# A change to a kernel

A Trainium2 kernel in raw Bass. Each change is traced through the code before it is run; then its result is given, and at the end why.

## The inputs

From the reference program:

~~~python
D_MODEL = 1024
BATCH = 1
SEQ = 1024
DEPTH = 1
DEC_BATCH = 8
DEC_SEQ = 1
PAST_LEN = 256
PAGE_SIZE = 128
HEAD_DIM = 64
DIL_PAIRS = ((128, 1), (512, 4), (2048, 16))
N_DIL = 3
H_G = D_MODEL // 256
N_A_HEADS = N_DIL * H_G
H_B = D_MODEL // 128
A_W = N_A_HEADS * HEAD_DIM
B_W = H_B * HEAD_DIM
N_IN = 3 * A_W + 3 * B_W + 2 * D_MODEL
BLK = 128
Q_BLK = 128
ALIBI_MAX = 8.0
SB_BIAS_INIT = -6.0
N_GROUPS = 4
E_PER = 8
N_EXPERTS = N_GROUPS * E_PER
TOP_K = 2
D_EXPERT = D_MODEL // 2
PLE_DIM = 256
EPS = 1e-6
kernel_name = 'dilated_stickbreak_hmoe_decoder_step'
_drawn_inputs = setup_inputs
def setup_inputs(seed: int = 0) -> dict:
    key = jax.random.key(seed)
    ks = iter(jax.random.split(key, 40))
    nrm = lambda shape, scale: jax.random.normal(next(ks), shape, jnp.float32) * scale
    gain = lambda shape: 1.0 + nrm(shape, 0.02)
    n_pages = PAST_LEN // PAGE_SIZE
    used = DEC_BATCH * n_pages
    n_pool = used + max(1, used // 4)
    page_table = jax.random.permutation(next(ks), n_pool)[:used].reshape(DEC_BATCH, n_pages).astype(jnp.int32)
    return {
        'x_prompt': nrm((BATCH, SEQ, D_MODEL), 1.0),
        'x_sample': nrm((DEC_BATCH, DEC_SEQ, D_MODEL), 1.0),
        'cache_win1': nrm((DEPTH, DEC_BATCH, min(DIL_PAIRS[0][0], PAST_LEN), 2, H_G, HEAD_DIM), 1.0),
        'cache_win2': nrm((DEPTH, DEC_BATCH, min(DIL_PAIRS[1][0], PAST_LEN), 2, H_G, HEAD_DIM), 1.0),
        'cache_win3': nrm((DEPTH, DEC_BATCH, min(DIL_PAIRS[2][0], PAST_LEN), 2, H_G, HEAD_DIM), 1.0),
        'cache_sb': nrm((DEPTH, n_pool, PAGE_SIZE, 2, H_B, HEAD_DIM), 1.0),
        'page_table': page_table,
        'p_prompt': nrm((DEPTH, BATCH, SEQ, PLE_DIM), 1.0),
        'p_sample': nrm((DEPTH, DEC_BATCH, DEC_SEQ, PLE_DIM), 1.0),
        'g_mix': gain((DEPTH, D_MODEL)),
        'w_in': nrm((DEPTH, D_MODEL, N_IN), D_MODEL ** -0.5),
        'w_oa': nrm((DEPTH, H_G * HEAD_DIM, D_MODEL), (H_G * HEAD_DIM) ** -0.5),
        'w_ob': nrm((DEPTH, B_W, D_MODEL), B_W ** -0.5),
        'b_sb': SB_BIAS_INIT + nrm((DEPTH, H_B), 0.5),
        'w_out': nrm((DEPTH, D_MODEL, D_MODEL), D_MODEL ** -0.5),
        'g_moe': gain((DEPTH, D_MODEL)),
        'w_rg': nrm((DEPTH, D_MODEL, N_GROUPS), D_MODEL ** -0.5),
        'b_rg': nrm((DEPTH, N_GROUPS), 0.01),
        'w_re': nrm((DEPTH, D_MODEL, N_GROUPS * E_PER), D_MODEL ** -0.5),
        'b_re': nrm((DEPTH, N_GROUPS * E_PER), 0.01),
        'w_up': nrm((DEPTH, N_EXPERTS, D_MODEL, D_EXPERT), D_MODEL ** -0.5),
        'w_gate': nrm((DEPTH, N_EXPERTS, D_MODEL, D_EXPERT), D_MODEL ** -0.5),
        'w_down': nrm((DEPTH, N_EXPERTS, D_EXPERT, D_MODEL), D_EXPERT ** -0.5),
        'g_ple': gain((DEPTH, D_MODEL)),
        'w_pg': nrm((DEPTH, D_MODEL, D_MODEL), D_MODEL ** -0.5),
        'w_pp': nrm((DEPTH, PLE_DIM, D_MODEL), PLE_DIM ** -0.5),
        'g_final': gain((D_MODEL,)),
    }
def setup_inputs(seed=0):
    import zlib
    import numpy as np
    out = dict(_drawn_inputs(seed))
    spreads = {}
    factors = {'g_mix': 2.838,
     'b_sb': 2.972,
     'b_rg': 24.183,
     'b_re': 13.815,
     'g_ple': 59.159,
     'g_final': 7.838,
     'cache_sb': 8.0,
     'g_moe': 3.97}
    for name, (base, spread) in spreads.items():
        noise = np.random.default_rng([zlib.crc32(name.encode()), seed]).standard_normal(out[name].shape)
        drawn = base * np.exp(spread * noise) if base else spread * noise
        out[name] = __import__('jax').numpy.asarray(drawn.astype(out[name].dtype))
    for name, factor in factors.items():
        out[name] = (out[name] * factor).astype(out[name].dtype)
    return out
~~~

## The kernel

This version passes the check below. Parts that the changes do not touch are left out, as marked.

~~~python
from contextlib import ExitStack
import concourse.bass as bass
from concourse import mybir
F32 = mybir.dt.float32
F32R = mybir.dt.float32r
I32 = mybir.dt.int32
ALU = mybir.AluOpType
ACT = mybir.ActivationFunctionType
AX = mybir.AxisListType.X
P = 128
D = 1024
KD = D // P
SEQ = 1024
DEC = 8
NT = SEQ + DEC
QT = SEQ // P
TT = QT + 1
# ... lines 18 to 42 left out
HALVES = [slice(0, KD // 2), slice(KD // 2, KD)]
NEG = -1.0e30
QUADS, QUAD = 4, 32
# ... lines 46 to 48 left out
def need(eng, sem, value):
    if not isinstance(value, int) or value > 0:
        eng.wait_ge(sem, value)
# ... lines 52 to 69 left out
class Ahead:
    def __init__(self, g, hold, sem):
# ... lines 72 to 74 left out
        HALF = 2 * DEC * GW
# ... lines 76 to 110 left out
def norm_and_project(nc, g, x_of):
    ctx = ExitStack()
    with ctx:
        sb = lambda n, s, d=F32: ctx.enter_context(nc.sbuf_tensor(n, s, d))
        sem = lambda n: ctx.enter_context(nc.semaphore(n))
# ... lines 116 to 142 left out
        gm_in, table, ssq, mean, root, inv, scaled, turned = map(sem, (
# ... lines 144 to 217 left out
        def _(pe):
            def turn(it, b, kept):
                pe.wait_ge(zc_full, it * 2 * NSPLIT + (b + 1) * NSPLIT)
                for n, (t0, m) in enumerate(GROUPS if kept else ()):
                    need(pe, zk_full, it * 4 + (2 * b + n - 1 - 4 * QUERIES))
                    for t in range(t0, t0 + m):
                        last = pe.transpose(tp[n][:, t - t0, :], zc[:, b, t * P:(t + 1) * P], ident[:, :])
                    last.then_inc(tp_full, 1)
                need(pe, tail_read, it * 2 + (b - 1))
                if not (final(it) and b == 1):
                    pe.wait_ge(zc_full, it * 2 * NSPLIT + (b + 1) * NSPLIT + 1)
                pe.transpose(tail[b], zc[:, b, SEQ:NT], ident[:, :]).then_inc(tail_full, 1)
            def chunk_part(b, s, ks):
                t = slice(s * NS, (s + 1) * NS)
# ... lines 232 to 236 left out
            def token_turn(t):
# ... lines 238 to 242 left out
                last.then_inc(turned, 1)
# ... lines 244 to 259 left out
            def step(it, shift, kept):
                if first(it):
                    first_chunks()
                    turn(it, 0, kept)
                    return
                for b in range(2):
# ... lines 266 to 270 left out
                    if b == 1:
                        turn(it, 0, kept)
                    else:
                        turn(it - 1, 1, kept and not opens(it))
            each_pass(pe, step)
            turn(PASSES - 1, 1, True)
        @block.scalar
        def _(act):
# ... lines 279 to 285 left out
            def square(t):
                r = rows(t)
                act.wait_ge(x_in[t % R], 16 * (t // R + 1))
                need(act, ssq, t)
                act.activation(sq[0:r, :], xt[t % R][0:r, :], ACT.Square, accum_out=ss[0:r, t:t + 1]).then_inc(ssq, 1)
            def norm_root(t):
                r = rows(t)
                act.wait_ge(mean, t + 1)
                act.activation(rt[0:r, t:t + 1], rt[0:r, t:t + 1], ACT.Sqrt).then_inc(root, 1)
            act.wait_ge(table, 1)
            act.activation(rstd[:, 0:1], rt[:, 0:1], ACT.Sqrt).then_inc(table, 1)
            for t in range(2):
                square(t)
                norm_root(t)
            for t in range(TT):
                r = rows(t)
                if t + 2 < TT:
                    square(t + 2)
                    norm_root(t + 2)
                act.wait_ge(turned, t + 1)
# ... lines 306 to 329 left out
        def _(dve):
# ... lines 331 to 333 left out
            def norm_mean(t):
                r = rows(t)
                dve.wait_ge(ssq, t + 1)
                if t == 0:
                    dve.wait_ge(table, 2)
                dve.tensor_scalar(rt[0:r, t:t + 1], ss[0:r, t:t + 1], 1.0 / D, EPS, ALU.mult, ALU.add).then_inc(mean, 1)
            def norm_inv(t):
                r = rows(t)
                dve.wait_ge(root, t + 1)
                dve.reciprocal(rstd[0:r, t:t + 1], rt[0:r, t:t + 1]).then_inc(inv, 1)
            def normed(t):
                r = rows(t)
                dve.wait_ge(inv, t + 1)
                need(dve, turned, t - 1)
                dve.scalar_tensor_tensor(out=xn[t % 2][0:r, :], in0=xt[t % R][0:r, :], scalar=rstd[0:r, t:t + 1],
                                         in1=gm[0:r, :], op0=ALU.mult, op1=ALU.mult).then_inc(scaled, 1)
            def low(t):
                r, at = rows(t), slice(t * P, t * P + rows(t))
# ... lines 352 to 354 left out
            norm_mean(0)
            norm_inv(0)
            dve.wait_ge(gm_in, 16)
            for t in range(TT + 1):
                if t < TT:
                    normed(t)
                if t == 0:
                    norm_mean(1)
                    norm_inv(1)
                if t + 2 < TT:
                    norm_mean(t + 2)
                if t >= 1:
                    low(t - 1)
                if t + 2 < TT:
                    norm_inv(t + 2)
# ... lines 370 to 431 left out
def stick_and_gates(nc, g, c0):
    ctx = ExitStack()
    with ctx:
        sb = lambda n, s, d=F32: ctx.enter_context(nc.sbuf_tensor(n, s, d))
        sem = lambda n: ctx.enter_context(nc.semaphore(n))
        ps = lambda n, s: ctx.enter_context(nc.psum_tensor(n, s, F32))
# ... lines 438 to 441 left out
        AB, KB, HALF = 7, 4, 512
# ... lines 443 to 461 left out
        S = ps("s_S", [P, 2, HALF])
# ... lines 463 to 473 left out
        gwh_full, gwl_full, acc_full, gate_full = map(sem, ("s_wh_full", "s_wl_full", "s_acc_full", "s_gate_full"))
# ... lines 475 to 518 left out
        def _(sp):
# ... lines 520 to 532 left out
            for s in range(LAST + 1):
# ... lines 534 to 541 left out
                for c in range(CH):
                    if evict_at[c * NSPLIT + NSPLIT - 1] == s:
                        sp.wait_ge(gate_full, (c + 1) * NSPLIT)
                        sp.dma_start(gT[c0 + c, :, :], gate[:, c % 2, :]).then_inc(g_out[c % 2], 16)
        @block.tensor
        def _(pe):
            def scores(st, c):
# ... lines 549 to 552 left out
                for b in range(2):
                    h = slice(b * HD, (b + 1) * HD)
# ... lines 555 to 557 left out
            def turn(u):
                pe.wait_ge(a_full, u + 1)
                for n, (t0, m) in enumerate(turn_groups(unit(u)[2] + 1)):
                    if first[u] + n >= 2:
                        read, value = read_of(first[u] + n - 2)
                        pe.wait_ge(read, value)
                    for t in range(m):
                        last = pe.transpose(tp[(first[u] + n) % 2][:, t * P:(t + 1) * P],
                                            take[:, u % AB, (t0 + t) * P:(t0 + t + 1) * P], ident[:, :])
                    last.then_inc(tp_full, 1)
            def values(st):
# ... lines 569 to 573 left out
                for t in range(i + 1):
                    for b in range(2):
                        h = slice(b * HD, (b + 1) * HD)
                        last = pe.matmul(O[st % 2][h, 0:P], v[p_ % 2][:, t, h], aT[:, b, t * P:(t + 1) * P],
                                         start=(t == 0), stop=(t == i), skip_group_check=True)
                last.then_inc(o_full, 1)
            def gates(m0, m1):
                for m in range(m0, m1):
                    grp, x = divmod(m, M)
                    c, s = divmod(grp, NSPLIT)
                    t = slice(s * NS, (s + 1) * NS)
                    if x == 0:
                        pe.wait_ge(gwl_full, c + 1)
                        need(pe, gate_full, grp - 1)
                    kk, part = divmod(x, 3)
                    lhs = (gwl, gwh, gwh)[part]
                    rhs = (uh, ul, uh)[part]
                    last = pe.matmul(acc[grp % 2][:, 0:NS], lhs[:, c % 2, kk, :], rhs[:, kk, t], start=(x == 0),
                                     stop=(x == M - 1), skip_group_check=True)
                    if x == M - 1:
                        last.then_inc(acc_full, 1)
            for s in range(LAST + 1):
# ... lines 596 to 601 left out
                if live(s, TURN):
                    turn(s - TURN)
# ... lines 604 to 606 left out
        def _(act):
# ... lines 608 to 611 left out
            def evict(grp):
# ... lines 613 to 618 left out
                act.activation(gate[:, c % 2, s * NS:(s + 1) * NS], acc[grp % 2][:, 0:NS], ACT.Copy).then_inc(gate_full, 1)
            cut(0)
            act.preload_act_table_set("sigmoid_and_others")
            for s in range(LAST + 1):
# ... lines 623 to 630 left out
                if s < U and piece(s // 2, s % 2) > 0:
                    st, c = divmod(s, 2)
                    p_, n = st // QT, piece(st, c)
                    cols = slice(c * HALF, c * HALF + n)
                    if st % QT == 0 and c == 0:
                        act.wait_ge(minus_full, p_ + 1)
                    for b in range(2):
# ... lines 638 to 641 left out
                        act.activation(keep[:, u % KB, cols], S[:, b, 0:n], ACT.Sigmoid, scale=-SCALE,
# ... lines 643 to 645 left out
                        act.activation(take[:, u % AB, cols], S[:, b, 0:n], ACT.Sigmoid, scale=SCALE,
# ... lines 647 to 707 left out
def dilated(nc, g):
    ctx = ExitStack()
    with ctx:
        sb = lambda n, s, d=F32: ctx.enter_context(nc.sbuf_tensor("d_" + n, s, d))
        sem = lambda n: ctx.enter_context(nc.semaphore("d_" + n))
        ps = lambda n, s: ctx.enter_context(nc.psum_tensor("d_" + n, s, F32))
# ... lines 714 to 717 left out
        HALF = SEQ // 2
# ... lines 719 to 733 left out
        def queries(u):
            if u < QT:
                return slice(u * P, (u + 1) * P)
            half, r = divmod(u - QT, STRIDE)
            return slice(half * HALF + r, (half + 1) * HALF, STRIDE)
        def keys(u, x, m):
            if x == 0:
                return slice((u + 1 - m) * P, (u + 1) * P)
            return slice((u - QT) % STRIDE, m * HALF, STRIDE)
# ... lines 743 to 791 left out
        S = [[ps(f"S{n}{b}", [P, 512]) for b in range(2)] for n in range(2)]
# ... lines 793 to 882 left out
        def _(pool):
# ... lines 884 to 898 left out
            for kk in range(CB):
                pool.wait_ge(boh_full, kk + 1)
                pool.tensor_tensor(bol[:, kk, :], obT[:, kk, :], boh[:, kk, :], ALU.subtract).then_inc(bol_full, 1)
# ... lines 902 to 904 left out
        def _(pe):
            def scores(a):
# ... lines 907 to 909 left out
                for x, m in parts(u):
                    if u in (0, QT):
                        pe.wait_ge(qk_in[p_][x], 32)
                    for b in range(2):
                        h = slice(b * HD, (b + 1) * HD)
                        last = pe.matmul(S[a % 2][b][:, c:c + m * P], q[h, x, queries(u)], k[h, x, keys(u, x, m)],
                                         start=True, stop=True, skip_group_check=True)
# ... lines 917 to 919 left out
            def turn(a):
                p_, u = place(a)
                for b in range(2):
                    pe.wait_ge(p_full, 2 * a + b + 1)
                    need(pe, pT_full[b], a)
                    for t in range(width(u) // P):
                        c = START[u] + t * P
                        last = pe.transpose(tp[b][:, t * P:(t + 1) * P], row[:, b, c:c + P], ident[:, :])
                    last.then_inc(tp_full, 1)
# ... lines 929 to 943 left out
            def values(a, at_step):
# ... lines 945 to 956 left out
                for n, (x, t) in enumerate(tiles):
                    for b in range(2):
                        h = slice(b * HD, (b + 1) * HD)
                        last = pe.matmul(O[h, 0:P], v[:, x, t, h], pT[:, a % 2, b, n * P:(n + 1) * P],
                                         start=(n == 0), stop=(n == len(tiles) - 1), skip_group_check=True)
# ... lines 962 to 974 left out
            def other_part(s):
                for m in range(first_m[s], first_m[s] + plan[s]):
                    piece, x = divmod(m, M)
                    c, t = piece // NSPLIT, slice(piece % NSPLIT * NS, (piece % NSPLIT + 1) * NS)
                    kk, n = divmod(x, 3)
# ... lines 980 to 982 left out
                    if piece == 0 and n == 0:
                        pe.wait_ge(bol_full, kk + 1)
                    last = pe.matmul(yacc[:, 0:NS], (wol, woh, woh)[n][:, c % 2, kk, :], (boh, bol, boh)[n][:, kk, t],
                                     start=(x == 0), stop=(x == M - 1), skip_group_check=True)
                    if x == M - 1:
                        last.then_inc(yacc_full, 1)
            for s in range(LAST):
# ... lines 990 to 993 left out
                if s in at_turn:
                    turn(at_turn[s])
# ... lines 996 to 1010 left out
        def _(act):
# ... lines 1012 to 1034 left out
            for kk in range(CB):
                act.activation(boh[:, kk, :], obT[:, kk, :], ACT.Copy).then_inc(boh_full, 1)
# ... lines 1037 to 1146 left out
def decode_and_gates(nc, g, chunks):
    ctx = ExitStack()
    with ctx:
        sb = lambda n, s, d=F32: ctx.enter_context(nc.sbuf_tensor(n, s, d))
        sem = lambda n: ctx.enter_context(nc.semaphore(n))
        ps = lambda n, s: ctx.enter_context(nc.psum_tensor(n, s, F32))
# ... lines 1153 to 1185 left out
        s_pick = small[:, 288:288 + QUADS]
# ... lines 1187 to 1213 left out
        gwh_full, gwl_full, acc_full, gate_full = map(sem, ("g_wh_full", "g_wl_full", "g_acc_full", "g_gate_full"))
# ... lines 1215 to 1237 left out
        def _(pool):
# ... lines 1239 to 1268 left out
            for j in range(QUADS):
                then(pool.affine_select(out=by_head(d_mask, H_G), in_=by_head(d_mask, H_G), compare_op=ALU.not_equal, fill=1.0,
                                        base=-(QUAD + H_G) * j, pattern=[[-QUADS * H_G, DEC // QUADS], [-1, H_G], [0, HD]],
                                        channel_multiplier=1))
            d_pick_v = d_pick.rearrange("p (x j) -> p x j", j=QUADS)
            rows_of = [[-QUADS * H_G, DEC // QUADS], [-(QUAD + H_G), QUADS]]
# ... lines 1275 to 1280 left out
            then(pool.affine_select(out=s_pick, in_=s_pick, compare_op=ALU.is_ge, fill=0.0, base=0, pattern=[[-QUAD, QUADS]],
                                    channel_multiplier=1))
            pool.affine_select(out=s_pick, in_=s_pick, compare_op=ALU.is_ge, fill=0.0, base=QUAD - 1, pattern=[[QUAD, QUADS]],
# ... lines 1284 to 1287 left out
            for j in range(QUADS):
                mask = pool.affine_select(out=by_head(s_mask, H_B), in_=by_head(s_mask, H_B), compare_op=ALU.not_equal, fill=1.0,
                                          base=-(QUAD + H_B) * j, pattern=[[0, 1], [-1, H_B], [0, HD]], channel_multiplier=1)
                if j < QUADS - 1:
# ... lines 1292 to 1383 left out
        def _(act):
# ... lines 1385 to 1393 left out
            def evict(grp):
# ... lines 1395 to 1401 left out
                act.activation(gate[:, c % 2, x * NS:(x + 1) * NS], acc[grp % 3][:, 0:NS], ACT.Copy).then_inc(gate_full, 1)
                if x == NSPLIT - 1:
                    act.wait_ge(gate_full, grp + 1)
# ... lines 1405 to 1433 left out
        def _(pe):
            def gates(grp, between):
                c, x = divmod(grp, NSPLIT)
                t = slice(x * NS, (x + 1) * NS)
                pe.wait_ge(gwl_full, c + 1)
                need(pe, gate_full, grp - 2)
                for kk in range(KD):
                    last = products(pe, acc[grp % 3][:, 0:NS], gwh[:, c % 2, kk, :], gwl[:, c % 2, kk, :], uh[:, kk, t],
                                    ul[:, kk, t], kk == 0, kk == KD - 1)
                    if kk == KD - 1:
                        last.then_inc(acc_full, 1)
                    if between and kk in (KD // 4 - 1, KD - 1):
                        between(kk // 4)
            def dilated_values(half):
                for x in range(2):
                    for j in range(QUADS):
                        last = pe.matmul(o_bank[0][j * QUAD:(j + 1) * QUAD, half * GW:(half + 1) * GW], pT[:, x, :],
                                         V[:, x, half * QUADS + j, :], start=(x == 0), stop=(x == 1), skip_group_check=True,
                                         tile_position=(0, j * QUAD))
                if half == 1:
                    last.then_inc(o_full, 1)
            def stick_values(half):
                if half == 0:
                    pe.wait_ge(d_own_full, 1)
                for x in range(PG):
                    for j in range(QUADS):
                        last = pe.matmul(o_bank[half][j * QUAD:(j + 1) * QUAD, :], aT[:, x, half * QUAD:(half + 1) * QUAD],
                                         PV[:, half * QUADS + j, x, :], start=(x == 0), stop=(x == PG - 1),
                                         skip_group_check=True, tile_position=(0, j * QUAD))
                last.then_inc(o_full, 1)
            def dilated_outputs():
                pe.wait_ge(d_own_full, 1)
                for c in range(2):
                    for half in range(2):
                        at = half * GW + c * P
                        last = pe.matmul(oT_ps[:, c, :], d_own[:, at:at + P], d_pick, start=(half == 0), stop=(half == 1),
                                         skip_group_check=True)
                last.then_inc(oT_full, 1)
            def stick_outputs():
                pe.wait_ge(s_own_full, 2)
                for c in range(CB):
                    for half in range(2):
                        last = pe.matmul(eoT_ps[:, c, half * QUADS:(half + 1) * QUADS], s_own[half][:, c * P:(c + 1) * P],
                                         s_pick, start=True, stop=True, skip_group_check=True)
# ... lines 1478 to 1512 left out
def merge_and_residual(nc, g, x_of):
    ctx = ExitStack()
    with ctx:
        sb = lambda n, s, d=F32: ctx.enter_context(nc.sbuf_tensor(n, s, d))
        sem = lambda n: ctx.enter_context(nc.semaphore(n))
        ps = lambda n, s: ctx.enter_context(nc.psum_tensor(n, s, F32))
        KA, RAW, SLOTS_, XT, BANK, RING = 2, 4, 3, 3, 512, 6
# ... lines 1520 to 1539 left out
        raw = flat2[:, 0:RAW * D].rearrange("p (k n) -> p k n", k=RAW)
# ... lines 1541 to 1566 left out
        wh_full, wl_full, small_in, acc_full, h_full, ssq, mean, root, inv, u2_full, tp_full, u2T_full, lg_full, lg_read, cleared = \
# ... lines 1568 to 1586 left out
        def _(sp):
# ... lines 1588 to 1592 left out
            def load_out(k):
                need(sp, wl_full, k - RAW + 1)
                sp.dma_start(raw[:, k % RAW, :], kp("w_out")[:, k, :]).then_inc(w_in[k % RAW], 16)
# ... lines 1596 to 1630 left out
        def _(pe):
            def group(j):
# ... lines 1633 to 1637 left out
                for i in range(q):
                    cols = slice((c + i) * P, (c + i + 1) * P)
                    for k in range(KA):
                        last = products(pe, bank[j % 2][:, i * n:(i + 1) * n], woh[:, k, cols], wol[:, k, cols],
                                        oh[:, k, t0:t0 + n], ol[:, k, t0:t0 + n], k == 0, k == KA - 1)
                last.then_inc(full, 1)
            def turn(v, half):
                r = rows(at(v))
                if half == 0:
                    pe.wait_ge(u2_full, v + 1)
                need(pe, u2T_full, 2 * v + half)
                for k in range(KD // 2):
                    col = (half * KD // 2 + k) * P
                    last = pe.transpose(tp[:, k, 0:r], u2[0:r, v % 2, col:col + P], ident[0:r, 0:r])
                last.then_inc(tp_full, 1)
# ... lines 1653 to 1663 left out
            for t in range(TT):
# ... lines 1665 to 1667 left out
                for k in range(KD):
# ... lines 1669 to 1672 left out
                    for c in range(2):
                        cols = slice(c * 512, (c + 1) * 512)
                        if t == DEC_AT:
                            pe.matmul(acc[t % 2][0:TWO, cols], both[:, k, :], wh[:, k, cols], start=(k == 0), stop=False,
                                      skip_group_check=True)
                            last = pe.matmul(acc[t % 2][0:r, cols], both[:, k, 0:r], wl[:, k, cols], start=False,
                                             stop=(k == KD - 1), skip_group_check=True)
                        else:
                            last = products(pe, acc[t % 2][0:r, cols], mTh[:, k, col:col + r], mTl[:, k, col:col + r],
                                            wh[:, k, cols], wl[:, k, cols], k == 0, k == KD - 1)
# ... lines 1683 to 1688 left out
                    if k == 5 and t >= 1:
                        turn(t - 1, 0)
                    if k == 7 and t >= 1:
                        turn(t - 1, 1)
            logits(TT - 2)
            for half in range(2):
                turn(TT - 1, half)
            logits(TT - 1)
        @block.scalar
        def _(act):
# ... lines 1699 to 1709 left out
            def high_out(k):
                act.wait_ge(w_in[k % RAW], 16 * (k // RAW + 1))
                act.activation(wh[:, k, :], raw[:, k % RAW, :], ACT.Copy).then_inc(wh_full, 1)
            def square(t):
                r = rows(at(t))
                act.wait_ge(h_full, t + 1)
                act.activation(sq[0:r, :], xt[t % XT][0:r, :], ACT.Square, accum_out=st[0:r, 0, t:t + 1]).then_inc(ssq, 1)
                act.dma_start(g["h_kept"][at(t) * P:at(t) * P + r, :], xt[t % XT][0:r, :]).then_inc(h_out[t % XT], 16)
            def norm_root(t):
                r = rows(at(t))
                act.wait_ge(mean, t + 1)
                act.activation(st[0:r, 1, t:t + 1], st[0:r, 1, t:t + 1], ACT.Sqrt).then_inc(root, 1)
# ... lines 1722 to 1740 left out
            for t in range(TT + 1):
                if t >= 1:
                    square(t - 1)
                for n, j in enumerate(inside.get(t, ())):
# ... lines 1745 to 1747 left out
                    if n == 0 and t >= 1:
                        norm_root(t - 1)
                if t >= 1:
                    if not inside.get(t, ()):
                        norm_root(t - 1)
# ... lines 1753 to 1756 left out
        def _(dve):
            def gated(j):
                _, _, q, _, n = GROUPS[j]
                dve.wait_ge(sig_full, j + 1)
                dve.tensor_tensor(part(j, 1), part(j, 1), part(j, 2), ALU.mult).then_inc(pb_full, 1)
                dve.wait_ge(full, j + 1)
                dve.tensor_tensor(part(j, 0), part(j, 0), bank[j % 2][:, 0:q * n], ALU.mult).then_inc(pa_full, 1)
                dve.wait_ge(pa_full, j + 1)
                dve.wait_ge(pb_full, j + 1)
                dve.tensor_tensor(part(j, 2), part(j, 0), part(j, 1), ALU.add).then_inc(summed, 1)
# ... lines 1767 to 1769 left out
            def low_out(k):
                dve.wait_ge(wh_full, k + 1)
                dve.tensor_tensor(wl[:, k, :], raw[:, k % RAW, :], wh[:, k, :], ALU.subtract).then_inc(wl_full, 1)
# ... lines 1773 to 1780 left out
            def norm_mean(t):
                r = rows(at(t))
                dve.wait_ge(ssq, t + 1)
                dve.tensor_scalar(st[0:r, 1, t:t + 1], st[0:r, 0, t:t + 1], 1.0 / D, EPS, ALU.mult, ALU.add).then_inc(mean, 1)
# ... lines 1785 to 1795 left out
            def turned(v):
                r = rows(at(v))
                need(dve, lg_full, v)
                for half in range(2):
                    dve.wait_ge(tp_full, 2 * v + half + 1)
                    dve.tensor_copy(u2T[:, half * KD // 2:(half + 1) * KD // 2, 0:r], tp[:, :, 0:r]).then_inc(u2T_full, 1)
# ... lines 1802 to 1812 left out
            gated(0)
            low_out(2)
            low(0)
            gated(1)
# ... lines 1817 to 1821 left out
            for t in range(TT + 2):
                if 1 <= t <= TT:
                    added(t - 1)
                for n, j in enumerate(inside.get(t, ())):
                    gated(j)
                    if n == 0 and t >= 1:
                        norm_mean(t - 1)
# ... lines 1829 to 1836 left out
                if 1 <= t <= TT and not inside.get(t, ()):
                    norm_mean(t - 1)
# ... lines 1839 to 1841 left out
                if 1 <= t <= TT:
                    turned(t - 1)
# ... lines 1844 to 1867 left out
def route(nc, g, p_all, p_last):
    ctx = ExitStack()
    with ctx:
        sb = lambda n, s, d=F32: ctx.enter_context(nc.sbuf_tensor("t_" + n, s, d))
        sem = lambda n: ctx.enter_context(nc.semaphore("t_" + n))
# ... lines 1873 to 2000 left out
        def _(pe):
            def turn(t):
                r = rows(t)
                if t == 0:
                    pe.wait_ge(p_in, 32)
                need(pe, pT_full, t - 1)
                for k in range(KP):
                    last = pe.transpose(tpp[t % 2][:, k, 0:r], pt[0:r, t, k * P:(k + 1) * P], g["ident"][0:r, 0:r])
                last.then_inc(tpp_full, 1)
            def product(t):
# ... lines 2011 to 2013 left out
                if t + 2 < TT:
                    turn(t + 2)
                pe.wait_ge(pTl_full, t + 1)
                need(pe, pps_full, t - 1)
                for c in range(2):
                    cols = slice(c * 512, (c + 1) * 512)
                    for k in range(KP):
                        last = products(pe, pp[t % 2][0:r, cols], pTh[:, t % 2, k, 0:r], pTl[:, t % 2, k, 0:r],
                                        wpph[:, k, cols], wppl[:, k, cols], k == 0, k == KP - 1)
# ... lines 2023 to 2030 left out
            turn(0)
            turn(1)
# ... lines 2033 to 2129 left out
def experts(nc, g):
    ctx = ExitStack()
    with ctx:
        sb = lambda n, s, d=F32: ctx.enter_context(nc.sbuf_tensor("x_" + n, s, d))
        sem = lambda n: ctx.enter_context(nc.semaphore("x_" + n))
        ps = lambda n, s: ctx.enter_context(nc.psum_tensor("x_" + n, s, F32))
# ... lines 2136 to 2210 left out
        def _(pe):
            def turn(new, b, it):
                pe.wait_ge(x_in[b], it * 16 + 16)
                by_k = x[:, b, :].rearrange("t (p k) -> t k p", k=KD)
                need(pe, xl_full, new)
                for k in range(KD):
                    last = pe.transpose(tpx[:, k, :], by_k[:, k, :], ident[:, :])
                last.then_inc(tpx_full, 1)
# ... lines 2219 to 2239 left out
            def down(n, b, it):
                pe.wait_ge(hl_full, n + 1)
                need(pe, y_read, n * 2)
                for k in range(KF):
                    pe.wait_ge(dl_full, n * KF + (k + 1))
                    for c in range(2):
                        cols = slice(c * 512, (c + 1) * 512)
                        last = products(pe, Y[c][:, :], hh[:, k, :], hl[:, k, :], wdh[:, k, cols], wdl[:, k, cols],
                                        k == 0, k == KF - 1)
                last.then_inc(d_used, 1)
            def step(it, j):
# ... lines 2251 to 2257 left out
                turn(it * 2 + j, j, it)
# ... lines 2259 to 2326 left out
        def _(dve):
# ... lines 2328 to 2334 left out
            def gated(n):
                dve.wait_ge(sg_full, n + 1)
                need(dve, hm_full, n)
                dve.tensor_tensor(gs[:, :], sg[:, :], G[:, :], ALU.mult).then_inc(gs_full, 1)
# ... lines 2339 to 2352 left out
            def step(it, j):
# ... lines 2354 to 2357 left out
                if one:
                    gated(one[0])
# ... lines 2360 to 2368 left out
            def end(np_):
                last = np_ * 2 - 1
                low_down(last - 1, 0)
                gated(last)
# ... lines 2373 to 2409 left out
def finish(nc, g, y_of):
    ctx = ExitStack()
    with ctx:
        sb = lambda n, s, d=F32: ctx.enter_context(nc.sbuf_tensor("f_" + n, s, d))
        sem = lambda n: ctx.enter_context(nc.semaphore("f_" + n))
        ps = lambda n, s: ctx.enter_context(nc.psum_tensor("f_" + n, s, F32))
        C = D // 2
# ... lines 2417 to 2430 left out
        raw = (g["x_wg"], g["x_wu"])
        uT8 = sb("uT8", [P, KD, DEC])
# ... lines 2433 to 2436 left out
        gate8 = ps("gate8", [P, D])
        quads = sem("quads")
        gp_in, gf_in, ssq, mean, root, inv, tp_full, uT_full, uTh_full, uTl_full, \
            gate_full, sig_full, mix, h_full, ssq2, mean2, \
            root2, inv2, yo_full = map(sem, (
                "gp_in", "gf_in", "ssq", "mean", "root", "inv", "tp_full", "uT_full", "uTh_full",
                "uTl_full", "gate_full", "sig_full", "mix", "h_full", "ssq2", "mean2", "root2", "inv2", "yo_full"))
# ... lines 2444 to 2461 left out
            for t in range(2, TT):
                load_h(t)
            for v in range(TT):
                sp.wait_ge(yo_full, v + 1)
                sp.dma_start(y_of(at(v)), yo[0:rows(at(v)), v % 2, :]).then_inc(y_out[v % 2], 16)
                if v + 2 < TT:
                    load_pps(v + 2)
            for b in range(2):
                sp.wait_ge(y_out[b], 16 * len(range(b, TT, 2)))
        @block.gpsimd
        def _(pool):
            np_ = pool.value_load(g["meta_row"][0:1, 2:3], min_val=0, max_val=(MAXBLK + 1) // 2 - MINPAIR) + MINPAIR
            for b in range(2):
                pool.wait_ge(g["x_y_out"][b], np_ * 16)
                pool.sem_inc(rows_landed, 1)
            pool.wait_ge(rows_landed, 2)
            for t in range(TT):
                need(pool, mix, 2 * (t - 1))
                for c in range(2):
                    pool.dma_start(y2[0:rows(at(t)), t % 2, c, :], ys[c * NT + at(t) * P:c * NT + at(t) * P + rows(at(t)), :])\
                        .then_inc(y_in[t % 2], 16)
        @block.tensor
        def _(pe):
            def turn(t):
                r = rows(at(t))
                pe.wait_ge(mix, 2 * t + 2)
                need(pe, uT_full, t)
                by_k = h[:, at(t), :].rearrange("t (p k) -> t k p", k=KD)
# ... lines 2490 to 2508 stand in the diff
                for k in range(KD):
                    last = products(pe, gate[0:r, cols], uTh[:, v % 2, k, 0:r], uTl[:, v % 2, k, 0:r],
# ... lines 2511 to 2517 stand in the diff
                gated_half(v, 1)
        @block.scalar
        def _(act):
# ... lines 2521 to 2527 stand in the diff
                act.wait_ge(mean, t + 1)
                act.activation(st[0:r, 1, t:t + 1], st[0:r, 1, t:t + 1], ACT.Sqrt).then_inc(root, 1)
            def high_parts(t):
                r = rows(at(t))
                need(act, gate_full, 2 * (t - 1))
                act.wait_ge(uT_full, t + 1)
                act.activation(uTh[:, t % 2, :, 0:r], uT[:, :, 0:r], ACT.Copy).then_inc(uTh_full, 1)
            def gate_out(v, c):
                r = rows(at(v))
                if c == 0:
                    act.wait_ge(inv, v + 1)
                    need(act, h_full, 2 * (v - 1) - 1)
                act.wait_ge(gate_full, 2 * v + c + 1)
                act.activation(sig[0:r, v % 2, c * C:(c + 1) * C], gate[0:r, c * C:(c + 1) * C], ACT.Sigmoid,
                               scale=st[0:r, 2, v:v + 1]).then_inc(sig_full, 1)
            def last_square(v):
# ... lines 2544 to 2550 stand in the diff
                    for c in range(2):
                        act.wait_ge(h_full, 2 * v + 2 * c + 2)
                        act.activation(sq[0:r, c * C:(c + 1) * C], h[0:r, at(v), c * C:(c + 1) * C], ACT.Square,
                                       accum_out=st[0:r, 3 + 3 * c, v:v + 1]).then_inc(ssq2, 1)
            def last_root(v):
                r = rows(at(v))
# ... lines 2557 to 2584 stand in the diff
                r = rows(at(t))
                dve.wait_ge(hs_in[t], 16)
                dve.wait_ge(y_in[t % 2], 32 * (t // 2 + 1))
                for c in range(2):
                    dve.scalar_tensor_tensor(out=h[0:r, at(t), :], in0=y2[0:r, t % 2, c, :], scalar=wt[0:r, c, at(t):at(t) + 1],
                                             in1=h[0:r, at(t), :], op0=ALU.mult, op1=ALU.add).then_inc(mix, 1)
                    dve.wait_ge(mix, 2 * t + c + 1)
            def norm_mean(t):
                r = rows(at(t))
                dve.wait_ge(ssq, t + 1)
                dve.tensor_scalar(st[0:r, 1, t:t + 1], st[0:r, 0, t:t + 1], 1.0 / D, EPS, ALU.mult,
                                  ALU.add).then_inc(mean, 1)
            def norm_inv(t):
                r = rows(at(t))
                dve.wait_ge(root, t + 1)
                dve.reciprocal(st[0:r, 2, t:t + 1], st[0:r, 1, t:t + 1]).then_inc(inv, 1)
            def turned(t):
                r = rows(at(t))
                dve.wait_ge(tp_full, t + 1)
                need(dve, uTl_full, t - 1)
                dve.tensor_tensor(uT8[:, :, :] if t == 0 else uT[:, :, 0:r], tp[:, :, 0:r], gp[:, :].unsqueeze(2).to_broadcast([P, KD, r]),
                                  ALU.mult).then_inc(uT_full, 1)
            def low_parts(t):
                r = rows(at(t))
                dve.wait_ge(uTh_full, t)
                dve.tensor_tensor(uTl[:, t % 2, :, 0:r], uT[:, :, 0:r], uTh[:, t % 2, :, 0:r], ALU.subtract)\
                    .then_inc(uTl_full, 1)
            def gated(v):
                r = rows(at(v))
                if v == TT - 1:
                    return last_gated(v)
                dve.wait_ge(sig_full, 2 * v + 2)
                dve.wait_ge(pps_in[v % 2], 16 * (v // 2 + 1))
                need(dve, y_out[v % 2], 16 * (v // 2))
                dve.tensor_tensor(yo[0:r, v % 2, :], sig[0:r, v % 2, :], pps[0:r, v % 2, :], ALU.mult)\
                    .then_inc(h_full, 1)
                dve.wait_ge(h_full, 2 * v + 1)
                dve.tensor_tensor(h[0:r, at(v), :], h[0:r, at(v), :], yo[0:r, v % 2, :], ALU.add).then_inc(h_full, 1)
            def last_gated(v):
                r = rows(at(v))
                dve.wait_ge(pps_in[v % 2], 16 * (v // 2 + 1))
                dve.wait_ge(y_out[v % 2], 16 * (v // 2))
                for c in range(2):
                    cols = slice(c * C, (c + 1) * C)
                    dve.wait_ge(sig_full, 2 * v + c + 1)
                    dve.tensor_tensor(yo[0:r, v % 2, cols], sig[0:r, v % 2, cols], pps[0:r, v % 2, cols], ALU.mult)\
                        .then_inc(h_full, 1)
                    dve.wait_ge(h_full, 2 * v + 2 * c + 1)
                    dve.tensor_tensor(h[0:r, at(v), cols], h[0:r, at(v), cols], yo[0:r, v % 2, cols], ALU.add).then_inc(h_full, 1)
            def last_mean(v):
                r = rows(at(v))
                if v == TT - 1:
                    dve.wait_ge(ssq2, v + 2)
                    dve.tensor_tensor(st[0:r, 3, v:v + 1], st[0:r, 3, v:v + 1], st[0:r, 6, v:v + 1], ALU.add).then_inc(halves, 1)
                    dve.wait_ge(halves, 1)
                dve.wait_ge(ssq2, v + 1)
                dve.tensor_scalar(st[0:r, 4, v:v + 1], st[0:r, 3, v:v + 1], 1.0 / D, EPS, ALU.mult,
                                  ALU.add).then_inc(mean2, 1)
            def last_norm(v):
                r = rows(at(v))
                dve.wait_ge(root2, v + 1)
                dve.reciprocal(st[0:r, 5, v:v + 1], st[0:r, 4, v:v + 1]).then_inc(inv2, 1)
                dve.wait_ge(inv2, v + 1)
# ... lines 2648 to 2680 stand in the diff
        def dram(n, s, d=F32):
            return nc.dram_tensor(n, s, d, kind="Internal").ap()
        def sb(n, s, d=F32):
            return ctx.enter_context(nc.sbuf_tensor(n, s, d))
        weights = ExitStack()
        def held(n, s, d=F32):
            return weights.enter_context(nc.sbuf_tensor(n, s, d))
        g = dict(g)
        g["zT"] = dram("zT", (CHUNKS, P, NT))
        g["ztok"] = dram("ztok", (NT, QKV))
        g["gT"] = nc.dram_tensor("gT", (2 * KD, P, NT), F32, kind="Internal").ap()
        g["xs"] = nc.dram_tensor("xs", (NT, D), F32, kind="Internal").ap()
        g["ys"] = nc.dram_tensor("ys", (ASG, D), F32, kind="Internal").ap()
        g["h_kept"] = dram("h_kept", (NT, D))
        g["ybT"] = dram("ybT", (KD, P, NT))
        g["pp_kept"] = dram("pp_kept", (NT, D))
        g["maxes"] = dram("maxes", (H_G // 2, 4, 2, SEQ))
        g["meta"] = nc.dram_tensor("meta", (P, 4), I32, kind="Internal").ap()
        g["ident"] = sb("ident", [P, P])
        g["ident_set"] = ctx.enter_context(nc.semaphore("ident_set"))
        g["pool_dma"] = [ctx.enter_context(nc.semaphore("pool_dma_" + n)) for n in (
            "ztok_out0", "ztok_out1", "rows_moved", "y_out0", "y_out1", "y_in0", "y_in1")]
        opening = {"qkv_in": [ctx.enter_context(nc.semaphore(f"s_qkv_in{j}")) for j in range(2)],
                   "gw_in": ctx.enter_context(nc.semaphore("s_g_w_in"))}
        for n in ("decode_out", "stick_out"):
            g[n] = [ctx.enter_context(nc.semaphore(f"{n}{j}")) for j in range(2)]
        g["kept"] = ctx.enter_context(nc.semaphore("kept"))
        g["logit"] = sb("logit", [P, TT, NR])
        g["from_token"], g["to_row"] = sb("from_token", [P, NB], I32), sb("to_row", [P, NB], I32)
# ... lines 2710 to 2801 left out
~~~

## The check

Each version is built for the chip and then run in the instruction-level simulator with its race detector on. The run must end, and the outputs must be finite and agree with the reference within bounds. A version can fail by a data race, a semaphore race, a deadlock, NaN or inf, wrong values, a read of memory that it has not written, or a refusal by the build. The simulator fills memory that was never written with NaN and refuses most reads of bytes that still belong to an earlier tile. The race detector takes semaphore waits and drains, with what follows from them, as order. Queue order serves between TensorE's matmuls and transposes, except in the row-tile case below; on another engine it does not order a compute instruction's write after an earlier compute instruction's read, whatever the distance. It also counts as data races, when nothing orders them, two engines on one PSUM bank and 32-partition quadrant, reads included; two matmuls from different row tiles of one tiling mode into one bank and quadrant; and two Pool instructions in which different Q7 cores both read or both write the same 16 partitions, the cores being counted from each operand's start partition. A wait on an engine's compute instruction covers its earlier compute instructions. Most reads of SBUF or PSUM bytes last written under another tensor's name are refused, padding included.

## Change 1, to the kernel above

~~~diff
--- before.py
+++ after.py
@@ -2490,19 +2490,20 @@
                 for k in range(KD):
                     last = pe.transpose(tp[:, k, 0:r], by_k[0:r, k, :], ident[0:r, 0:r])
                 last.then_inc(tp_full, 1)
+            def decode_half(c):
+                cols = slice(c * C, (c + 1) * C)
+                if c == 0:
+                    pe.wait_ge(uT_full, 1)
+                for kk in range(KD // QUADS):
+                    for j in range(QUADS):
+                        k = j * (KD // QUADS) + kk
+                        last = pe.matmul(gate8[j * QUAD:j * QUAD + DEC, cols], uT8[:, k, :], raw[c][:, k, :],
+                                         start=(kk == 0), stop=(kk == KD // QUADS - 1), skip_group_check=True,
+                                         tile_position=(0, j * QUAD))
+                last.then_inc(gate_full, 1)
             def gated_half(v, c):
                 r = rows(at(v))
                 cols = slice(c * C, (c + 1) * C)
-                if v == 0:
-                    pe.wait_ge(uT_full, 1)
-                    for kk in range(KD // QUADS):
-                        for j in range(QUADS):
-                            k = j * (KD // QUADS) + kk
-                            last = pe.matmul(gate8[j * QUAD:j * QUAD + DEC, cols], uT8[:, k, :], raw[c][:, k, :],
-                                             start=(kk == 0), stop=(kk == KD // QUADS - 1), skip_group_check=True,
-                                             tile_position=(0, j * QUAD))
-                    last.then_inc(gate_full, 1)
-                    return
                 if v >= 2:
                     pe.wait_ge(sig_full, (v - 1) * 2 + c + 1)
                 pe.wait_ge(uTl_full, v)
@@ -2511,7 +2512,10 @@
                                     wpgh[c][:, k, :], wpgl[c][:, k, :], k == 0, k == KD - 1)
                 last.then_inc(gate_full, 1)
             turn(0)
-            for v in range(TT):
+            turn(1)
+            for c in range(2):
+                decode_half(c)
+            for v in range(1, TT):
                 gated_half(v, 0)
                 if v + 1 < TT:
                     turn(v + 1)
@@ -2521,7 +2525,7 @@
             def square(t):
                 r = rows(at(t))
                 act.wait_ge(mix, 2 * t + 2)
-                need(act, ssq2, t - 1)
+                need(act, ssq2, t - 3)
                 act.activation(sq[0:r, :], h[0:r, at(t), :], ACT.Square, accum_out=st[0:r, 0, t:t + 1]).then_inc(ssq, 1)
             def norm_root(t):
                 r = rows(at(t))
@@ -2544,7 +2548,7 @@
                 r = rows(at(v))
                 if v < TT - 1:
                     act.wait_ge(h_full, 2 * v + 2)
-                    act.wait_ge(ssq, v + 2)
+                    act.wait_ge(ssq, min(TT, v + 4))
                     act.activation(sq[0:r, :], h[0:r, at(v), :], ACT.Square, accum_out=st[0:r, 3, v:v + 1]).then_inc(ssq2, 1)
                 else:
                     act.activation(st[0:r, 1, v:v + 1], st[0:r, 1, v:v + 1], ACT.Sqrt)
@@ -2557,28 +2561,33 @@
                 act.wait_ge(mean2, v + 1)
                 act.activation(st[0:r, 4, v:v + 1], st[0:r, 4, v:v + 1], ACT.Sqrt).then_inc(root2, 1)
             square(0)
+            square(1)
+            high_parts(1)
             norm_root(0)
-            square(1)
             norm_root(1)
-            high_parts(1)
             act.wait_ge(gate_full, 2)
             act.activation(near8, gate8[0:DEC, :], ACT.Copy).then_inc(quads, 1)
+            square(2)
+            norm_root(2)
             act.wait_ge(inv, 1)
             act.wait_ge(quads, QUADS)
             act.activation(sig[0:DEC, 0, :], near8, ACT.Sigmoid, scale=st[0:DEC, 2, 0:1]).then_inc(sig_full, 2)
-            for v in range(1, TT + 1):
+            for v in range(1, TT - 1):
+                gate_out(v, 0)
+                high_parts(v + 1)
+                if v + 2 < TT:
+                    square(v + 2)
+                gate_out(v, 1)
                 last_square(v - 1)
-                if v + 1 < TT:
-                    square(v + 1)
+                if v + 2 < TT:
+                    norm_root(v + 2)
                 last_root(v - 1)
-                if v + 1 < TT:
-                    norm_root(v + 1)
-                if v < TT:
-                    gate_out(v, 0)
-                if v + 1 < TT:
-                    high_parts(v + 1)
-                if v < TT:
-                    gate_out(v, 1)
+            last_square(TT - 2)
+            last_root(TT - 2)
+            for c in range(2):
+                gate_out(TT - 1, c)
+            last_square(TT - 1)
+            last_root(TT - 1)
         @block.vector
         def _(dve):
             def mixed(t):
@@ -2648,33 +2657,38 @@
                 dve.scalar_tensor_tensor(out=yo[0:r, v % 2, :], in0=h[0:r, at(v), :], scalar=st[0:r, 5, v:v + 1],
                                          in1=gf[0:r, :], op0=ALU.mult, op1=ALU.mult).then_inc(yo_full, 1)
             mixed(0)
+            mixed(1)
             dve.wait_ge(gp_in, 16)
             turned(0)
+            turned(1)
             norm_mean(0)
+            norm_mean(1)
+            low_parts(1)
             norm_inv(0)
-            mixed(1)
-            norm_mean(1)
             norm_inv(1)
-            turned(1)
-            low_parts(1)
+            mixed(2)
             for j in range(1, QUADS):
                 dve.wait_ge(quads, j)
                 dve.tensor_tensor(near8, near8, gate8[j * QUAD:j * QUAD + DEC, :], ALU.add).then_inc(quads, 1)
-            mixed(2)
+            norm_mean(2)
+            norm_inv(2)
             dve.wait_ge(gf_in, 16)
-            for v in range(1, TT + 1):
+            for v in range(1, TT - 1):
+                turned(v + 1)
+                low_parts(v + 1)
+                if v + 2 < TT:
+                    mixed(v + 2)
                 gated(v - 1)
-                if 1 < v < TT - 1:
-                    mixed(v + 1)
+                if v + 2 < TT:
+                    norm_mean(v + 2)
                 last_mean(v - 1)
-                if v + 1 < TT:
-                    norm_mean(v + 1)
+                if v + 2 < TT:
+                    norm_inv(v + 2)
                 last_norm(v - 1)
-                if v + 1 < TT:
-                    norm_inv(v + 1)
-                if v + 1 < TT:
-                    turned(v + 1)
-                    low_parts(v + 1)
+            for v in range(TT - 2, TT):
+                gated(v)
+                last_mean(v)
+                last_norm(v)
 def build(nc, g):
     ctx = ExitStack()
     with ctx:
~~~

### Trace

1. Hunks in order.
 - PE: the `v == 0` branch of `gated_half` becomes `decode_half(c)`. It touches `uT8`, `raw`, `gate8`, `gate_full`.
 - PE order: `turn(0)`, `turn(1)`, both decode halves, then v = 1..8.
 - ACT `square`: its wait on `ssq2` goes from t-1 to t-3.
 - ACT `last_square`: its wait on `ssq` goes from v+2 to `min(TT, v + 4)`.
 - ACT body: `square(0)`, `square(1)`, `high_parts(1)`, roots 0 and 1, near8 copy, `square(2)`, root 2, decode sigmoid, a reordered loop v = 1..7 and a tail.
 - DVE body: mixed/turned/mean/inv run one tile earlier, in a loop v = 1..7 with a tail for v = 7, 8.
 SEQ = 1024 and P = 128 give QT = 8, TT = 9. Tile 0 is the decode tile (r = 8).

2. PE start. `turn(1)` waits for mix 4 and `uT_full` 1. `uT_full` 1 comes from `turned(0)`, which has read tp, so rewriting tp is ordered. `decode_half(0)` waits for `uT_full` 1 and `decode_half(1)` follows on the same queue, so the removed wait for c = 1 is not lost. The printed PE lines hold no wait for `raw`, before or after; its loading is in left-out lines, and the reads of `raw[0]` move later. The column tiles of `gate8` share row tile 0, so the row-tile exception does not apply.

3. `gate_full` counts: decode gives 1 and 2, and `gated_half(v, c)` gives 2v+c+1, so 3, 4 for v = 1 and 17, 18 for v = 8. `gate_out` waits for exactly 2v+c+1. `gated_half(2, 0)` waits for `sig_full` 3: the decode sigmoid adds 2 and `gate_out(1, 0)` adds the third. The overwrite of gate is covered.

4. uT, uTh and uTl. `turned(1)` needs `uTl_full` 0, but the decode tile went to `uT8`, so uT has no earlier user here. `high_parts(1)` waits for `uT_full` 2. `low_parts(1)` waits for `uTh_full` 1. `turned(2)` waits for `uTl_full` 1, which follows both readers of uT. `high_parts(3)` rewrites slot 1 after `gate_full` 4, so after `gated_half(1, 1)`. `low_parts(3)` follows `uTh_full` 3, which carries that wait. The ring holds.

5. Deadlock at the start? ACT now stops at `high_parts(1)` before `norm_root(0)`. The DVE reaches `turned(1)` with only mixed 0, mixed 1, `gp_in` and `turned(0)` before it, and no `root`. PE supplies tp 2 from mix 4. So `uT_full` 2 arrives. Then `norm_mean(0)`, `norm_mean(1)`, `low_parts(1)`, `norm_inv(0)`, `norm_inv(1)` each find ACT already past the matching step. `mixed(2)` needs y_in[0] at 64; Pool needs mix 2 for it. `quads` 1 needs `gate_full` 2, and ACT posts it before `square(2)`. No cycle.

6. Deadlock in the loop, v = 1. DVE `turned(2)` needs `turn(2)` (mix 6, `uT_full` 2), and `low_parts(2)` needs `high_parts(2)`, which stands after `gate_out(1, 0)` (inv 2, `gate_full` 3). `mixed(3)` lets `square(3)` pass. `gated(0)` needs `sig_full` 2. `norm_mean(3)` needs ssq 4. `last_mean(0)` needs `ssq2` 1, for which ACT first needs `gate_full` 4, after `turn(2)`. `norm_root(3)` and `last_root(0)` match the DVE order. A middle trip, v = 4: `gate_out(4, 0)` needs inv 5 and `h_full` 5, from `norm_inv(4)` at v = 2 and `gated(2)` at v = 3. It runs.

7. Tail. At v = 7 ACT skips `square(9)`. `last_square(6)` waits for ssq min(9, 10) = 9, which exists. `last_square(7)` needs `h_full` 16 from `gated(7)`, fed by `sig_full` 16. `gate_out(8, c)` needs inv 9 and `h_full` 13. `last_gated(8)` gives `h_full` 17 to 20, and the two halves of `last_square(8)` wait for 18 and 20. `ssq2` ends at 10, the v+2 of `last_mean(8)`. The run can end.

8. h. `gated(v)` rewrites h at tile v after `sig_full` 2v+2 (2v+1 for the first half at v = 8), an ACT instruction later than `square(v)`. That increment also follows `gate_full`, later on PE than `turn(v)`. Both earlier readers are covered.

9. Scratch `sq`. Both `square` and `last_square` write `sq[0:r, :]` with no parity. Which wait orders each write with the one before?
 - `square(3)`: previous write `square(2)`; `norm_root(2)` between them waits for mean 3, which the DVE posts after ssq 3.
 - `last_square(0)`: ssq 4, hence `square(3)`.
 - `square(4)`: `ssq2` 1, hence `last_square(0)`. The t-3 and v+4 shifts fit the new order.
 - `last_square(6)` after `last_square(5)`: `last_root(5)` waits for mean2 6, after `ssq2` 6.
 - `square(2)` after `square(1)`: `norm_root(1)` waits for mean 2, after ssq 2.
 - `square(1)` after `square(0)`: adjacent now. The removed neighbour `norm_root(0)` waited for mean 1, hence ssq 1, and it has moved below.

10. Does another wait close that pair? `need(act, ssq2, t - 3)` is need of -2, so nothing. `act.wait_ge(mix, 2 * t + 2)` waits for mix 4 from `mixed(1)`. The DVE lines before that are `mixed(0)` and `mixed(1)`, whose waits are `hs_in`, `y_in` and `mix`. Pool's DMAs for t = 0, 1 need mix at most 0. None of these descends from ssq 1. So `square(0)` writes `sq[0:8, :]` and `square(1)` writes `sq[0:128, :]`, overlapping in eight partitions, with only ACT queue order between them.

11. Does queue order serve? The Trainium skill says ScalarE's queue is strict FIFO, but it also describes same-engine hazards without a semaphore; it states no completion guarantee for two writes on ScalarE. The check grants queue order to TensorE and otherwise counts waits and drains. The old `need(act, ssq2, t - 1)` and the `ssq` wait in `last_square` serve exactly such same-queue rewrites of `sq`. The data are discarded, so values would not change.

12. near8. `square(2)` now stands between its copy and its sigmoid. Where near8 lives is in left-out lines, so nothing rests on it. The DVE adds are chained by `quads`, and ACT waits for `QUADS`.

13. Weighing: counts, rings and progress hold. The one opening is the rewrite of `sq[0:8, :]` by `square(1)`, unordered on every schedule. The forecast is a data race in SBUF; the doubt left is whether two ScalarE writes in queue order are reported.

Verdict before the run: it fails with a data race (chance of passing: 25 in 100).

### Result

The version failed with a data race.

~~~text
RaceCondition: Single-core race (core 0)
WRITE(x_x) without proper synchronization with prior op WRITE(x_x) which is Activation instruction #1243, but this WRITE is only synchronized with Activation instructions through #1242.
Prior Instruction I-13779 : ACT Activation wait:S[f_mix]>=2 out=[dt.float32@x_x_set:[[2048, 8], [1, 1024]], dt.float32@f_st_set:[[63, 8], [1, 1]]] in=[dt.float32@u2_set+8192:[[9216, 8], [1, 1024]], 0, 1, 0] func=ActivationFunctionType.Square  update:S[f_ssq]++1
Current Instruction I-13781 : ACT Activation wait:S[f_mix]>=4 out=[dt.float32@x_x_set:[[2048, 128], [1, 1024]], dt.float32@f_st_set+1:[[63, 128], [1, 1]]] in=[dt.float32@u2_set:[[9216, 128], [1, 1024]], 0, 1, 0] func=ActivationFunctionType.Square  update:S[f_ssq]++1
~~~

## Trying a fix

Steps 9 and 10 found it: I-13779 is `square(0)`, #1243, and I-13781 is `square(1)`; both write `sq`, printed as `x_x`, on rows 0 to 7. The second waits only for `f_mix` 4. The repair can supply `ssq` 1 between them.

~~~diff
--- before.py
+++ after.py
@@ -2562,4 +2562,5 @@
                 act.activation(st[0:r, 4, v:v + 1], st[0:r, 4, v:v + 1], ACT.Sqrt).then_inc(root2, 1)
             square(0)
+            act.wait_ge(ssq, 1)
             square(1)
             high_parts(1)
~~~

`ssq` 1 comes from `square(0)` itself, already issued, so the new wait orders the rewrite and cannot deadlock; no count changes. The other `sq` rewrites are covered through `mean`, `mean2`, `ssq` and `ssq2`. What remains is a fault that this one hid, chiefly `near8`, whose place is in left-out lines and across whose life `square(2)` and `mixed(2)` now run. A pass is the likelier result. Chance of passing: 79 in 100.

The patched version passed the check.

The run confirms that `act.wait_ge(ssq, 1)` orders the two writes and that the `near8` doubt, a guess at left-out lines, hid no fault that the check reports; the patched version was not run on a chip. The patch cures the fault. It holds `square(1)` until `square(0)` has completed and keeps the whole reorder. Moving `norm_root(0)` back between them would also mend it, at the cost of that move.

## Why change 1 failed

The deciding rule comes from the check's statement and the message: for the race detector, ScalarE queue order does not order the two writes; a semaphore wait or a drain must. Before the change the wait for mean 1 in `norm_root(0)`, which stood between the squares, supplied it.

Likely only the checker objects: no printed line reads `sq`, both squares accumulate into different columns of st, and the Trainium skill calls ScalarE's queue strict FIFO. Not run on a chip.

The trace in hindsight. The forecast was right, and by the real cause. Steps 9 and 10 decided it: the adjacent pair, the moved `norm_root(0)` with mean 1, and need of -2 hold when recounted.

Step 5 has one false phrase, "each find ACT already past the matching step": when the DVE reaches `norm_inv(0)`, `norm_root(0)` may still lie ahead, since it stands after `high_parts(1)`; `norm_inv(0)` simply waits for root 1. The conclusion of no cycle stands, and the patched version ran to the end.

The result settles step 13's doubt: two ScalarE writes in queue order are reported. Steps 2 and 12 left raw and near8 to left-out lines, and the pass of the patched version shows no fault in either. Step 10 presumes, though not all their lines are printed, that the hs_in loads do not descend from ssq 1.

To carry over. When a reorder on an engine other than TensorE brings together two instructions that write the same bytes, scratch included, check whether the instruction moved from between them held the only wait that descends from the first write, and evaluate each `need` at the first trips, where it may emit nothing.
